# A change to a kernel

A Trainium2 kernel in Tile. Each change is traced through the code before it is run; then its result is given, and at the end why.

## The inputs

From the reference program:

~~~python
D_MODEL = 1024
BATCH = 1
SEQ = 256
DEPTH = 2
HEAD_DIM = 64
MIX_WIDTH = D_MODEL
DIFF_WIDTH = MIX_WIDTH // 2
DIFF_HEADS = DIFF_WIDTH // (2 * HEAD_DIM)
SWA_WIDTH = MIX_WIDTH - DIFF_WIDTH
SWA_Q_HEADS = SWA_WIDTH // HEAD_DIM
SWA_KV_HEADS = 2
SWA_GROUP = SWA_Q_HEADS // SWA_KV_HEADS
WINDOW = 128
BLOCK = 128
D_FF = ((8 * D_MODEL // 3 + 127) // 128) * 128
ROPE_THETA = 10000.0
ALPHA = (2.0 * DEPTH) ** 0.25
BETA = (8.0 * DEPTH) ** -0.25
LN_EPS = 1e-5
RMS_EPS = 1e-5
DQ = DIFF_HEADS * 2 * HEAD_DIM
DK = DIFF_HEADS * 2 * HEAD_DIM
DV = DIFF_HEADS * 2 * HEAD_DIM
SQ = SWA_Q_HEADS * HEAD_DIM
SK = SWA_KV_HEADS * HEAD_DIM
SV = SWA_KV_HEADS * HEAD_DIM
IN_COLS = DQ + DK + DV + SQ + SK + SV
kernel_name = "hymba_diffattn_swa_macaron_deepnorm_encoder"
_drawn_inputs = setup_inputs
def setup_inputs(seed: int = 0) -> dict:
    key = jax.random.key(seed)
    ks = jax.random.split(key, 14)
    f32 = jnp.float32
    x = jax.random.normal(ks[0], (BATCH, SEQ, D_MODEL), f32)
    positions = jnp.broadcast_to(jnp.arange(SEQ, dtype=jnp.int32)[None, :], (BATCH, SEQ))
    col_scale = jnp.concatenate([
        jnp.ones((DQ + DK,), f32), jnp.full((DV,), BETA, f32),
        jnp.ones((SQ + SK,), f32), jnp.full((SV,), BETA, f32)])
    w_in = jax.random.normal(ks[1], (DEPTH, D_MODEL, IN_COLS), f32) * (D_MODEL ** -0.5) * col_scale
    w_out = jax.random.normal(ks[2], (DEPTH, MIX_WIDTH, D_MODEL), f32) * (MIX_WIDTH ** -0.5) * BETA
    diff_lambda = jax.random.normal(ks[3], (DEPTH, 4, HEAD_DIM), f32) * 0.1
    diff_subln_g = 1.0 + 0.02 * jax.random.normal(ks[4], (DEPTH, 2 * HEAD_DIM), f32)
    swa_sink = 0.5 * jax.random.normal(ks[5], (DEPTH, SWA_Q_HEADS), f32)
    ffn1_w_in = jax.random.normal(ks[6], (DEPTH, D_MODEL, 2 * D_FF), f32) * (D_MODEL ** -0.5)
    ffn1_w_out = jax.random.normal(ks[7], (DEPTH, D_FF, D_MODEL), f32) * (D_FF ** -0.5) * BETA
    ffn2_w_in = jax.random.normal(ks[8], (DEPTH, D_MODEL, 2 * D_FF), f32) * (D_MODEL ** -0.5)
    ffn2_w_out = jax.random.normal(ks[9], (DEPTH, D_FF, D_MODEL), f32) * (D_FF ** -0.5) * BETA
    ln_g = 1.0 + 0.02 * jax.random.normal(ks[10], (DEPTH, 3, D_MODEL), f32)
    ln_b = 0.02 * jax.random.normal(ks[11], (DEPTH, 3, D_MODEL), f32)
    return {"x": x, "positions": positions, "w_in": w_in, "w_out": w_out,
            "diff_lambda": diff_lambda, "diff_subln_g": diff_subln_g, "swa_sink": swa_sink,
            "ffn1_w_in": ffn1_w_in, "ffn1_w_out": ffn1_w_out,
            "ffn2_w_in": ffn2_w_in, "ffn2_w_out": ffn2_w_out,
            "ln_g": ln_g, "ln_b": ln_b}
def setup_inputs(seed=0):
    import zlib
    import numpy as np
    out = dict(_drawn_inputs(seed))
    spreads = {}
    factors = {'diff_lambda': 5.643, 'diff_subln_g': 8.0, 'swa_sink': 8.0}
    for name, (base, spread) in spreads.items():
        noise = np.random.default_rng([zlib.crc32(name.encode()), seed]).standard_normal(out[name].shape)
        drawn = base * np.exp(spread * noise) if base else spread * noise
        out[name] = __import__('jax').numpy.asarray(drawn.astype(out[name].dtype))
    for name, factor in factors.items():
        out[name] = (out[name] * factor).astype(out[name].dtype)
    return out
~~~

## The kernel

This version passes the check below.

~~~python
import math
from contextlib import ExitStack
import concourse.bass as bass
import concourse.tile as tile
from concourse import mybir
from concourse.masks import make_identity
from concourse._compat import with_exitstack
F32 = mybir.dt.float32
F32R = mybir.dt.float32r
BF16 = mybir.dt.bfloat16
I32 = mybir.dt.int32
AF = mybir.ActivationFunctionType
ALU = mybir.AluOpType
AX = mybir.AxisListType
PSUM = bass.MemoryType.PSUM
PE = mybir.EngineType.PE
P = 128
SEQ = 256
D = 1024
KT = D // P
DFF = 2816
JT = DFF // P
DEPTH = 2
HD = 64
ALPHA = (2.0 * DEPTH) ** 0.25
LN_EPS = 1e-5
RMS_EPS = 1e-5
SCALE = HD ** -0.5
NEG = -(2.0 ** 100)
MAGIC = 1.5 * 2.0 ** 23
TAIL = 7
SPLIT = 3
TCUT = 3
LOOK = 8
NB = 4
LATER = 100
WARM = 9
STR = (3, 4, 5, 6, 7, 8)
PLAN = "o o S o S S S S S"
ORDER = """
P dq 0 2; P dk 0 1; P dq 0 1; P dk 0 2; X; P dq 0 1; P dk 0 1; P dk 1 1; P dq 1 1; P dk 1 1; P dq 1 1; P dk 1 1;
P dq 1 1; P dk 1 1; P dv 1 1; P sk 0 2; P dq 1 1; P sk 1 1; T dk 0; T dq 0; P sk 1 2; P sk 0 1; T dk 1; P sq 1
1; P sk 0 1; S d 0; S d 0; T dq 1; P sk 1 1; P dv 1 1; P sq 0 1; P dv 0 1; P dv 1 1; P sq 0 1; P dv 1 1; S d 1;
S d 1; T sk 0; P sq 0 2; A 0 0; T sk 1; P dv 0 3; A 0 1; T sq 0; V 0; S s 0; A 1 0; S s 0; A 1 1; G; P sq 1 2; Y
0; P sq 1 1; V 1; O 0 2; T sq 1; O 0 2; B 0 0; S s 1; B 0 1; Y 1; W 0 0; W 0 1; S s 1; O 1 1; O 0 1; O 1 1; O 0
3; B 1 0; B 1 1; W 1 0; W 1 1; O 1 2; Z; O 1 4
"""
class Weights:
    def __init__(self, tc, pool, tmp, srcs):
        self.tc, self.nc, self.pool, self.tmp, self.srcs = tc, tc.nc, pool, tmp, srcs
        self.made = []
    def _halves(self, i, raw, nm=""):
        nc = self.nc
        n = raw.shape[-1]
        wh = self.pool.tile([P, 1024], F32R, tag="wh", name=f"wh{i}{nm}", bufs=9)
        wl = self.pool.tile([P, 1024], F32R, tag="wl", name=f"wl{i}{nm}", bufs=9)
        nc.scalar.copy(wh[:, 0:n], raw)
        nc.vector.tensor_tensor(wl[:, 0:n], raw, wh[:, 0:n].bitcast(F32), ALU.subtract)
        return [tuple(w[:, c : c + 512] for w in (wh, wl)) for c in range(0, n, 512)]
    def _make_pair(self, i):
        nc, dv = self.nc, self.nc.vector
        r0, r1, ta = (self.pool.tile([P, 1024], F32, tag="raw", name=f"raw{i}{c}", bufs=5) for c in "abt")
        for r, src in zip((r0, r1), self.srcs[i][1:]):
            nc.sync.dma_start(r, src)
        t4 = self.tmp.tile([P, 512], F32, tag="tmp", name=f"t4_{i}")
        a, b = slice(0, 512), slice(512, 1024)
        with self.tc.high_priority(-LATER):
            dv.tensor_tensor(ta[:, a], r0[:, b], r0[:, a], ALU.subtract)
            dv.tensor_tensor(ta[:, b], r0[:, b], r1[:, b], ALU.add)
            dv.tensor_tensor(r0[:, b], r1[:, b], ta[:, a], ALU.add)
            dv.tensor_tensor(t4, r1[:, a], r0[:, b], ALU.subtract)
            b21, b22 = self._halves(i, r1, "b")
            t1, t3 = self._halves(i, ta, "t")
            b11, t2 = self._halves(i, r0, "a")
            (t4,) = self._halves(i, t4, "f")
        self.made.append((b11, b21, b22, t4, t1, t2, t3))
    def _slots(self, i):
        return 4 if self.srcs[i][0] == "S" else 1
    def _make(self, i):
        nc = self.nc
        if self.srcs[i][0] == "S":
            return self._make_pair(i)
        raw = self.pool.tile([P, 1024], F32, tag="raw", name=f"raw{i}", bufs=5)
        wh = self.pool.tile([P, 1024], F32R, tag="wh", name=f"wh{i}", bufs=9)
        wl = self.pool.tile([P, 1024], F32R, tag="wl", name=f"wl{i}", bufs=9)
        n = 512 if i < 3 else 1024
        src = self.srcs[i]
        rows = src if isinstance(src, tuple) else (src,)
        for c in range(0, 1024, n):
            s = slice(c, c + n)
            for q, r in enumerate(rows):
                h = P // len(rows)
                (nc.sync if i or c else nc.scalar).dma_start(raw[q * h : (q + 1) * h, s], r[:, s])
            with self.tc.high_priority(0 if i < 3 else -LATER):
                nc.scalar.copy(wh[:, s], raw[:, s])
                nc.vector.tensor_tensor(wl[:, s], raw[:, s], wh[:, s].bitcast(F32), ALU.subtract)
        self.made.append((wh, wl))
    def upto(self, n):
        while len(self.made) < min(n, len(self.srcs)):
            self._make(len(self.made))
    def get(self, i):
        n, live = i, 0
        while n < len(self.srcs) and live + self._slots(n) <= LOOK + 1:
            live += self._slots(n)
            n += 1
        self.upto(n)
        return self.made[i]
@with_exitstack
def encoder_kernel(
    ctx: ExitStack,
    tc: tile.TileContext,
    x_tok: bass.AP,
    x_tr: bass.AP,
    pos: bass.AP,
    inv: bass.AP,
    f1_b: bass.AP,
    f1_in: bass.AP,
    f1_out: bass.AP,
    m_in: bass.AP,
    m_in2: bass.AP,
    m_out: bass.AP,
    f2_b: bass.AP,
    f2_in: bass.AP,
    f2_out: bass.AP,
    lam_v: bass.AP,
    sub_g: bass.AP,
    sink: bass.AP,
    ln_g: bass.AP,
    ln_b: bass.AP,
    out: bass.AP,
):
    nc = tc.nc
    ctx.enter_context(tc.manual_schedule(engines={PE}))
    cp = ctx.enter_context(tc.tile_pool(name="cp", bufs=1))
    wp = ctx.enter_context(tc.tile_pool(name="wp", bufs=1))
    gp = ctx.enter_context(tc.tile_pool(name="gp", bufs=11))
    xp = ctx.enter_context(tc.tile_pool(name="xp", bufs=5))
    tp = ctx.enter_context(tc.tile_pool(name="tp", bufs=7))
    sp = ctx.enter_context(tc.tile_pool(name="sp", bufs=4))
    ps = ctx.enter_context(tc.tile_pool(name="ps", bufs=8, space=PSUM))
    mm = nc.tensor.matmul
    dv = nc.vector
    singles = [k for k in range(JT) if k // 2 not in STR]
    singles, tail = singles[: len(singles) - TAIL], singles[len(singles) - TAIL :]
    plan, left, pairs = [], list(singles), list(STR)
    for u in PLAN.split():
        plan.append((u, (left if u == "o" else pairs).pop(0)))
    assert not left and not pairs
    def out_rows(w):
        row = lambda k: w[k * P : (k + 1) * P, :]
        rows = [row(k) if u == "o" else ("S", row(2 * k), row(2 * k + 1)) for u, k in plan]
        return rows + [row(k) for k in tail]
    srcs = []
    for l in range(DEPTH):
        srcs += [f1_b[l, k] for k in range(KT)]
        srcs += [f1_in[l, j, s] for j in range(JT - NB) for s in range(2)]
        srcs += out_rows(f1_out[l])
        for c in range(3):
            srcs += [m_in[l, c, q] for q in range(4)]
        srcs += [m_in2[l, q] for q in range(2)]
        srcs += [m_in[l, 3, q] for q in range(4)]
        srcs += [m_out[l, k * P : (k + 1) * P, :] for k in range(KT // 2)]
        srcs += [tuple(m_out[l, 512 + 256 * v + HD * n : 512 + 256 * v + HD * (n + 1), :] for v in range(2))
                 for n in range(KT // 2)]
        srcs += [f2_b[l, k] for k in range(KT)]
        srcs += [f2_in[l, j, s] for j in range(JT - NB) for s in range(2)]
        srcs += out_rows(f2_out[l])
    W = Weights(tc, wp, tp, srcs)
    wi = 0
    xx = cp.tile([P, KT, 2, 2, P], F32R, name="xx")
    warm = cp.tile([P, 1], F32, name="warm")
    nc.gpsimd.memset(warm, 0.0)
    nc.scalar.activation(warm, warm, AF.Silu)
    one = nc.const_aps.tensor
    wps = ps.tile([P, 512], F32, tag="b", name="wps")
    for _ in range(WARM):
        mm(wps, one(1.0, [P, P], BF16), one(1.0, [P, 512], BF16), start=True, stop=True)
    def load_xt(k0, k1):
        k = slice(k0, k1)
        xr = tp.tile([P, 2, k1 - k0, P], F32, tag="tmp", name=f"xr{k0}")
        nc.sync.dma_start(xr, x_tr[:, :, k, :])
        xv = xr.rearrange("p t k c -> p k t c")
        dv.tensor_copy(xx[:, k, 0], xv)
        dv.tensor_tensor(xx[:, k, 1], xv, xx[:, k, 0].bitcast(F32), ALU.subtract)
    for k0, k1 in ((0, 1), (1, 2), (2, 4), (4, 6), (6, 8)):
        load_xt(k0, k1)
        W.upto(k1)
    x = []
    def load_x():
        for t in range(2):
            xt = xp.tile([P, D], F32, tag="x", name=f"x_in{t}")
            nc.sync.dma_start(xt, x_tok[t * P : (t + 1) * P, :])
            x.append(xt)
    ident = cp.tile([P, P], F32, name="ident")
    make_identity(nc, ident)
    mask = cp.tile([P, 3, P], F32, name="mask")
    nc.gpsimd.memset(mask, 0.0)
    nc.gpsimd.affine_select(out=mask[:, 2, :], in_=mask[:, 2, :], compare_op=ALU.is_ge, fill=NEG,
                            base=0, pattern=[[-1, P]], channel_multiplier=1)
    nc.gpsimd.affine_select(out=mask[:, 0, :], in_=mask[:, 0, :], compare_op=ALU.is_ge, fill=NEG,
                            base=0, pattern=[[1, P]], channel_multiplier=-1)
    mask = mask.rearrange("p a b -> p (a b)")
    mhalf = cp.tile([P, 4], F32, name="mhalf")
    nc.gpsimd.memset(mhalf, -0.5)
    pos_i = cp.tile([P, 2], I32, name="pos_i")
    inv_t = cp.tile([P, 32], F32, name="inv_t")
    cos_t = cp.tile([P, 2, 2, HD], F32, name="cos_t")
    sin_t = cp.tile([P, 2, 2, HD], F32, name="sin_t")
    def rotary():
        nc.sync.dma_start(pos_i, pos)
        nc.sync.dma_start(inv_t, inv.partition_broadcast(P))
        pos_f = cp.tile([P, 2], F32, name="pos_f")
        dv.tensor_copy(pos_f, pos_i)
        rt = tp.tile([P, 7, 2, 32], F32, tag="tmp", name="rt")
        a, d2, d1, d0, n, th, r = (rt[:, i] for i in range(7))
        for t in range(2):
            dv.tensor_scalar(a[:, t, :], inv_t, pos_f[:, t : t + 1], None, ALU.mult)
        def rnd(o, i, f):
            dv.tensor_scalar(o, i, f, MAGIC, ALU.mult, ALU.add)
            dv.tensor_scalar(o, o, MAGIC, None, ALU.subtract)
        def fma(o, i, f, b):
            dv.scalar_tensor_tensor(o, i, f, b, ALU.mult, ALU.add)
        two_pi = 2.0 * math.pi
        def parts(v, e):
            hi = round(v * 2.0 ** e) / 2.0 ** e
            return hi, v - hi
        ds = ((d2, 24), (d1, 17), (d0, 10))
        rho = {}
        for d, e in ds:
            rnd(d, a, 2.0 ** -e)
            fma(a, d, -(2.0 ** e), a)
            rho[e] = _centred(e)
        fma(th, d2, rho[24], a)
        fma(th, d1, rho[17], th)
        fma(th, d0, rho[10], th)
        rnd(n, th, 1.0 / two_pi)
        pa, pb = parts(two_pi, 13)
        fma(r, n, -pa, a)
        for d, e in ds:
            fma(r, d, parts(rho[e], 13)[0], r)
        fma(r, n, -pb, r)
        for d, e in ds:
            fma(r, d, parts(rho[e], 13)[1], r)
        lim = 3.1415925
        dv.tensor_scalar(r, r, lim, -lim, ALU.min, ALU.max)
        dv.tensor_scalar(a, r, -1.0, None, ALU.mult)
        dv.tensor_tensor(a, a, r, ALU.max)
        dv.tensor_scalar(a, a, -1.0, math.pi / 2, ALU.mult, ALU.add)
        nc.scalar.activation(sin_t[:, 1, :, 32:64], r, AF.Sin)
        nc.scalar.activation(cos_t[:, 1, :, 0:32], a, AF.Sin)
        dv.tensor_copy(cos_t[:, 1, :, 32:64], cos_t[:, 1, :, 0:32])
        dv.tensor_scalar(sin_t[:, 1, :, 0:32], sin_t[:, 1, :, 32:64], -1.0, None, ALU.mult)
        for tab in (cos_t, sin_t):
            dv.tensor_scalar(tab[:, 0], tab[:, 1], SCALE, None, ALU.mult)
    def load_gb(l, n):
        gt = wp.tile([P, D], F32, tag="lng", name=f"lng{l}{n}")
        nc.sync.dma_start(gt, ln_g[l, n].partition_broadcast(P))
        bt = wp.tile([P, D], F32, tag="lnb", name=f"lnb{l}{n}")
        nc.sync.dma_start(bt, ln_b[l, n].partition_broadcast(P))
        return gt, bt
    def to_xt(src, t, nm, hs=(0, 1), gain=None):
        with tc.high_priority():
            for h in hs:
                tr = ps.tile([P, 4, P], F32, tag="b", name=f"tr_{nm}{t}{h}")
                for i in range(4):
                    c = (4 * h + i) * P
                    nc.tensor.transpose(tr[:, i, :], src[:, c : c + P], ident)
                dh = xx[:, 4 * h : 4 * h + 4, 0, t, :]
                dl = xx[:, 4 * h : 4 * h + 4, 1, t, :]
                if gain is None:
                    nc.scalar.copy(dh, tr)
                    dv.tensor_tensor(dl, tr, dh.bitcast(F32), ALU.subtract)
                else:
                    nc.scalar.mul(dh, tr, gain)
                    dv.scalar_tensor_tensor(dl, tr, gain, dh.bitcast(F32), ALU.mult, ALU.subtract)
    def layer_norm(acc, t, c, gb, nm, last=False):
        with tc.high_priority():
            z = xp.tile([P, D], F32, tag="x", name=f"x_{nm}{t}")
            st = sp.tile([P, len(acc), 6], F32, tag="st", name=f"st_{nm}{t}")
            for i, (s, a, *_) in enumerate(acc):
                dv.scalar_tensor_tensor(z[:, s], a, c / ALPHA, x[t][:, s], ALU.mult, ALU.add)
                dv.bn_stats(st[:, i, :], z[:, s])
            mv = sp.tile([P, 2], F32, tag="mv", name=f"mv_{nm}{t}")
            dv.bn_aggr(mv, st.rearrange("p a b -> p (a b)"))
            rs = sp.tile([P, 1], F32, tag="rs", name=f"rs_{nm}{t}")
            dv.tensor_scalar(rs, mv[:, 1:2], LN_EPS / (ALPHA * ALPHA), None, ALU.add)
            nc.gpsimd.tensor_tensor(rs, rs, mhalf[:, 0:1], ALU.pow)
            for h in range(2):
                s = slice(512 * h, 512 * h + 512)
                dv.scalar_tensor_tensor(z[:, s], z[:, s], mv[:, 0:1], gb[0][:, s], ALU.subtract, ALU.mult)
            for i, (a, b) in enumerate(((0, 512), (512, 768), (768, 1024)) if last and t else ((0, 512), (512, 1024))):
                s = slice(a, b)
                dv.scalar_tensor_tensor(z[:, s], z[:, s], rs, gb[1][:, s], ALU.mult, ALU.add)
                if last:
                    (nc.scalar if i == 2 else nc.sync).dma_start(out[t * P : (t + 1) * P, s], z[:, s])
        x[t] = z
    def ffn(l, n, last=False):
        nonlocal wi
        nm = f"{l}{n}"
        gs = [gp.tile([P, 2, 2, SEQ], F32R, tag="g", name=f"g_{nm}_{q}") for q in range(JT // 2)]
        def first(ts, mid=None):
            hp = [[ps.tile([P, 512], F32, tag="b", name=f"hb_{nm}_{t}{s}") for s in range(2)] for t in ts]
            for k in range(KT):
                wh, wl = W.get(wi + k)
                parts = ((0, wh, 0), (0, wl, 1), (1, wh, 2))
                if wi + k < 3:
                    todo = [(t, hb, parts[e], s) for s in range(2) for e in (0, 2, 1) for t, hb in zip(ts, hp)]
                elif wi == 0 and k < KT - 1:
                    todo = [(t, hb, parts[e], s) for e in (0, 2, 1) for t, hb in zip(ts, hp) for s in range(2)]
                else:
                    todo = [(t, hb, p, s) for t, hb in zip(ts, hp) for p in parts for s in range(2)]
                for t, hb, (g, ww, e), s in todo:
                    mm(hb[s], xx[:, k, g, t, :], ww[:, 512 * s : 512 * s + 512],
                       start=(k == 0 and e == 0), stop=(k == KT - 1 and e == 2))
                if k == KT - 3 and mid is not None:
                    mid()
            out = []
            for t, hb in zip(ts, hp):
                sg = tp.tile([P, 512], F32, tag="tmp", name=f"sgb_{nm}_{t}")
                nc.scalar.activation(sg, hb[0], AF.Silu)
                gv = tp.tile([P, 512], F32, tag="tmp", name=f"gvb_{nm}_{t}")
                dv.tensor_tensor(gv, sg, hb[1], ALU.mult)
                out.append(gv)
            return out
        def first_t(gv, t):
            tr = ps.tile([P, 4, P], F32, tag="b", name=f"trg_{nm}{t}")
            for i in range(4):
                nc.tensor.transpose(tr[:, i, :], gv[:, i * P : (i + 1) * P], ident)
            for q in range(2):
                a = slice(t * P, (t + 1) * P)
                dh = gs[q][:, :, 0, a]
                nc.scalar.copy(dh, tr[:, 2 * q : 2 * q + 2, :])
                dv.tensor_tensor(gs[q][:, :, 1, a], tr[:, 2 * q : 2 * q + 2, :], dh.bitcast(F32), ALU.subtract)
        def col(*js, flip=False):
            nonlocal wi
            ts = []
            for j in js:
                hs = [ps.tile([P, 2, SEQ], F32, tag="b", name=f"h{'gu'[s]}_{nm}_{j}") for s in range(2)]
                tl = tp.tile([P, 2, SEQ], F32, tag="tl", name=f"tl_{nm}_{j}", bufs=2)
                ws = [W.get(wi), W.get(wi + 1)]
                wi += 2
                ts.append((j, hs, tl, ws))
            def wide(hs, ws, s):
                for k in range(KT):
                    mm(hs[s], ws[s][0][:, k * P : (k + 1) * P], xx[:, k], start=(k == 0 and not flip),
                       stop=(k == KT - 1 and flip), skip_group_check=flip)
            def narrow(hs, ws, s):
                for k in range(KT):
                    mm(hs[s][:, 1, :], ws[s][1][:, k * P : (k + 1) * P], xx[:, k, 0], start=(k == 0 and flip),
                       stop=(k == KT - 1 and not flip), skip_group_check=flip)
            one, two = (narrow, wide) if flip else (wide, narrow)
            for j, hs, tl, ws in ts:
                for s in range(2):
                    one(hs, ws, s)
            for j, hs, tl, ws in ts:
                for s in range(2):
                    two(hs, ws, s)
                    nc.scalar.copy(tl[:, s], hs[s][:, 1, :])
                    dv.tensor_tensor(tl[:, s], hs[s][:, 0, :], tl[:, s], ALU.add)
                nc.scalar.activation(tl[:, 0], tl[:, 0], AF.Silu)
                gv = tl[:, 1]
                dv.tensor_tensor(gv, tl[:, 0], gv, ALU.mult)
                q, jj = divmod(j, 2)
                n = P if q in STR and jj == 0 else SEQ
                nc.scalar.copy(gs[q][:, jj, 0, 0:n], gv[:, 0:n])
                dv.tensor_tensor(gs[q][:, jj, 1, 0:n], gv[:, 0:n], gs[q][:, jj, 0, 0:n].bitcast(F32), ALU.subtract)
                if q in STR and jj:
                    sums(q, ts[0][2][:, 1], gv)
        sm = {}
        def sums(q, g0, g1):
            f = tp.tile([P, 4, P], F32, tag="tmp", name=f"sf_{nm}_{q}")
            if STR.index(q) < 3:
                s = xp.tile([P, 2, 4, P], F32R, tag="x", name=f"s_{nm}_{q}")
                sh, sl = s[:, 0], s[:, 1]
            else:
                sh, sl = (tp.tile([P, 4, P], F32R, tag="tmp", name=f"s{c}_{nm}_{q}") for c in "hl")
            a11, a21, a12, a22 = g0[:, 0:P], g0[:, P:SEQ], g1[:, 0:P], g1[:, P:SEQ]
            dv.tensor_tensor(f[:, 0], a21, a22, ALU.subtract)
            dv.tensor_tensor(f[:, 1], a11, f[:, 0], ALU.subtract)
            dv.tensor_tensor(f[:, 2], a21, a11, ALU.subtract)
            dv.tensor_tensor(f[:, 3], a12, f[:, 1], ALU.subtract)
            nc.scalar.copy(sh, f)
            dv.tensor_tensor(sl, f, sh.bitcast(F32), ALU.subtract)
            sm[q] = sh, sl
        first_x = l == 0 and n == 0
        if first_x:
            g0, g1 = first((0, 1))
        else:
            (g0,) = first((0,), lambda: to_xt(x[1], 1, f"x{nm}"))
            (g1,) = first((1,))
        wi += KT
        if not first_x:
            first_t(g0, 0)
        col(NB)
        if first_x:
            first_t(g0, 0)
        first_t(g1, 1)
        for j in (NB + 1, *range(NB + 2, JT, 2)):
            col(*((j,) if j == NB + 1 else (j, j + 1)), flip=(j % 4 == 0 or j == NB + 1))
            if first_x and j == NB + 2:
                load_x()
                rotary()
            if j == JT - 6:
                gb = load_gb(l, n)
                if n == 0:
                    load_mix(l)
        k0, k1 = singles[0], tail[-1]
        kl = tail[-SPLIT]
        acc = [[(slice(512 * h, 512 * h + 512), ps.tile([P, 512], F32, tag="b", name=f"acc_{nm}_{t}{h}"),
                 k0, tail[-SPLIT - 1] if last and t and h else k1) for h in range(2)] for t in range(2)]
        fin = acc[1]
        def step(k, w, t, todo):
            wh, wl = w
            q, kk = divmod(k, 2)
            gh = gs[q][:, kk, 0, t * P : (t + 1) * P]
            gl = gs[q][:, kk, 1, t * P : (t + 1) * P]
            for g, ww, e in ((gh, wh, 0), (gh, wl, 1), (gl, wh, 2)):
                for s, a, ka, kb in todo:
                    mm(a, g, ww[:, s], start=(k == ka and e == 0), stop=(k == kb and e == 2))
        pp = {}
        def pair(q, w, first, final):
            b11, b21, b22, t4, t1, t2, t3 = w
            if first:
                for c in (5, 7, 1, 6):
                    pp[c] = ps.tile([P, 512], F32, tag="b", name=f"pp_{nm}_{c}")
            sh, sl = sm[q]
            blk = lambda kk, t: [gs[q][:, kk, e, t * P : (t + 1) * P] for e in range(2)]
            smb = lambda c: (sh[:, c], sl[:, c])
            s1, s2, s3, s4 = (smb(c) for c in range(4))
            for o, (ah, al), (bh, bl) in (
                (acc[0][0][1], blk(1, 0), b21),
                (acc[0][1][1], s4, b22),
                (pp[5], s1, t1),
                (pp[7], s3, t3),
                (pp[1], blk(0, 0), b11),
                (pp[6], s2, t2),
                (acc[1][0][1], blk(1, 1), t4),
            ):
                own = any(o is p for p in pp.values())
                for e, (g, ww) in enumerate(((ah, bh), (ah, bl), (al, bh))):
                    mm(o, g, ww, start=(own and first and e == 0), stop=(own and final and e == 2))
        for u, k in plan:
            w = W.get(wi)
            wi += 1
            if u == "S":
                pair(k, w, k == STR[0], k == STR[-1])
            else:
                for t in range(2):
                    step(k, w, t, acc[t])
        v = tp.tile([P, 512], F32, tag="tmp", name=f"v_{nm}")
        c = 0.5 / ALPHA
        lo, hi = slice(0, 512), slice(512, 1024)
        add = lambda xs, p: dv.scalar_tensor_tensor(xs, p, c, xs, ALU.mult, ALU.add)
        nc.scalar.copy(v, pp[1])
        add(x[0][:, lo], pp[1])
        dv.tensor_tensor(v, pp[6], v, ALU.add)
        u5 = tp.tile([P, 512], F32, tag="tmp", name=f"u_{nm}")
        dv.tensor_tensor(u5, pp[5], v, ALU.add)
        add(x[0][:, hi], u5)
        dv.tensor_tensor(v, pp[7], v, ALU.add)
        add(x[1][:, lo], v)
        dv.tensor_tensor(v, pp[5], v, ALU.add)
        add(x[1][:, hi], v)
        ws = []
        for k in tail:
            ws.append(W.get(wi))
            wi += 1
            step(k, ws[-1], 0, acc[0])
        layer_norm(acc[0], 0, 0.5, gb, nm, last)
        if last:
            fin = [acc[1][0]] + [(slice(o, o + 256), ps.tile([P, 256], F32, tag="b", name=f"acc_{nm}_1{o}"),
                                  kl, k1) for o in (512, 768)]
        todo = [(i, acc[1]) for i in range(TAIL - SPLIT)]
        todo += [(i, [c]) for c in fin for i in range(TAIL - SPLIT, TAIL)]
        for n_, (i, cs) in enumerate(todo):
            if n_ == len(todo) - TCUT and not last:
                to_xt(x[0], 0, f"y{nm}")
            step(tail[i], ws[i], 1, cs)
            if last and cs is acc[1] and i == TAIL - SPLIT - 1:
                s, a = acc[1][1][:2]
                dv.scalar_tensor_tensor(x[1][:, s], a, 0.5 / ALPHA, x[1][:, s], ALU.mult, ALU.add)
        layer_norm(fin, 1, 0.5, gb, nm, last)
    mixc = {}
    def load_mix(l):
        lv = sp.tile([P, 4, HD], F32, tag="lv", name=f"lv{l}", bufs=1)
        nc.sync.dma_start(lv, lam_v[l].partition_broadcast(P))
        gsb = sp.tile([P, 1], F32, tag="gsb", name=f"gsb{l}", bufs=1)
        nc.sync.dma_start(gsb, sub_g[l].rearrange("(p o) -> p o", o=1))
        snk = sp.tile([P, 8], F32, tag="snk", name=f"snk{l}", bufs=1)
        nc.sync.dma_start(snk, sink[l].partition_broadcast(P))
        mixc[l] = (lv, gsb, snk)
    def mixer(l):
        nonlocal wi
        lam_init = 0.8 - 0.6 * math.exp(-0.3 * l)
        lv, gsb, snk = mixc[l]
        lp = sp.tile([P, 2, HD], F32, tag="lp", name=f"lp{l}", bufs=1)
        lvv = lv.rearrange("p (a b) d -> p a b d", a=2)
        dv.tensor_tensor(lp, lvv[:, :, 0, :], lvv[:, :, 1, :], ALU.mult)
        ls = sp.tile([P, 2], F32, tag="ls", name=f"ls{l}", bufs=1)
        dv.tensor_reduce(ls, lp, AX.X, ALU.add)
        le = sp.tile([P, 2], F32, tag="le", name=f"le{l}", bufs=1)
        nlam = sp.tile([P, 1], F32, tag="nlam", name=f"nlam{l}", bufs=1)
        dv.tensor_scalar(gsb, gsb, 1.0 - lam_init, None, ALU.mult)
        qT = [gp.tile([P, 4, SEQ], F32R, tag="g", name=f"dqT{l}{i}") for i in range(2)]
        kT = [gp.tile([P, 4, SEQ], F32R, tag="g", name=f"dkT{l}{i}") for i in range(2)]
        sqT = [gp.tile([P, 4, SEQ], F32R, tag="g", name=f"sqT{l}{i}") for i in range(2)]
        sk2 = gp.tile([P, 2, SEQ], F32R, tag="g", name=f"skT{l}")
        skT = [sk2[:, i : i + 1, :] for i in range(2)]
        vs = sp.tile([P, 2, P], F32, tag="vs", name=f"vs{l}", bufs=1)
        vd = gp.tile([P, 2, 4 * P], F32, tag="g", name=f"vd{l}")
        def proj(w0, npc, t, nm):
            cols = 512 if npc == 4 else 256
            per = 1024 // cols
            pt = ps.tile([P, 512], F32, tag="b", name=f"pj_{l}_{nm}{t}")
            def part(k0):
                for k in (k0, k0 + 1):
                    wh, wl = W.get(w0 + k // per)
                    s = slice((k % per) * cols, (k % per) * cols + cols)
                    o = pt[:, 0:cols]
                    mm(o, xx[:, k, 0, t, :], wh[:, s], start=(k == 0), stop=False)
                    mm(o, xx[:, k, 0, t, :], wl[:, s], start=False, stop=False)
                    mm(o, xx[:, k, 1, t, :], wh[:, s], start=False, stop=(k == KT - 1))
            return pt, [lambda k=k: part(k) for k in range(0, KT, 2)]
        def rope_(pt, nh, t, nm, perm=False):
            w = nh * HD
            src = pt[:, 0:w].rearrange("p (h d) -> p h d", d=HD)
            m1 = tp.tile([P, 512], F32, tag="tmp", name=f"m1_{l}_{nm}{t}")
            m2 = tp.tile([P, 512], F32, tag="tmp", name=f"m2_{l}_{nm}{t}")
            r = tp.tile([P, 512], F32, tag="tmp", name=f"r_{l}_{nm}{t}")
            m1v = m1[:, 0:w].rearrange("p (h d) -> p h d", d=HD)
            m2v = m2[:, 0:w].rearrange("p (h d) -> p h d", d=HD)
            tab = int(nm[-1] == "k")
            c = cos_t[:, tab, t : t + 1, :].to_broadcast([P, nh, HD])
            dv.tensor_tensor(m1v, src, c, ALU.mult)
            sn = sin_t[:, tab, t : t + 1, :].to_broadcast([P, nh, HD]).rearrange("p h (x d) -> p h x d", x=2)
            dv.tensor_tensor(m2v.rearrange("p h (x d) -> p h x d", x=2),
                             src.rearrange("p h (x d) -> p h x d", x=2)[:, :, ::-1, :], sn, ALU.mult)
            if perm:
                pv = "p (kv i d) -> p kv i d"
                ro = r[:, 0:w].rearrange("p (i kv d) -> p kv i d", kv=2, d=HD)
                dv.tensor_tensor(ro, m1[:, 0:w].rearrange(pv, kv=2, d=HD), m2[:, 0:w].rearrange(pv, kv=2, d=HD), ALU.add)
            else:
                dv.tensor_tensor(r[:, 0:w], m1[:, 0:w], m2[:, 0:w], ALU.add)
            return r
        def rope(*a):
            with tc.high_priority():
                return rope_(*a)
        def transp(r, n, dst, t, nm):
            tr = ps.tile([P, 4, P], F32, tag="b", name=f"tq_{l}_{nm}{t}")
            for i in range(n):
                nc.tensor.transpose(tr[:, i, :], r[:, i * P : (i + 1) * P], ident)
            a = slice(t * P, (t + 1) * P)
            nc.scalar.copy(dst[0][:, :, a], tr[:, 0:n, :])
            dv.tensor_tensor(dst[1][:, :, a], tr[:, 0:n, :], dst[0][:, :, a].bitcast(F32), ALU.subtract)
        def qk(os, q, k, h, kh, qt):
            b = slice(qt * P, (qt + 1) * P)
            for i, (m, n) in enumerate(((0, 0), (0, 1), (1, 0))):
                for c, o in enumerate(os):
                    a = slice(64 * c, 64 * c + 64)
                    mm(o, q[m][a, h, b], k[n][a, kh, :], start=(i == 0), stop=(i == 2))
        def diff_scores(qt, u):
            nm = f"{l}{qt}{u}"
            with tc.high_priority():
                sc = [ps.tile([P, 2, SEQ], F32, tag="b", name=f"sd{nm}{c}") for c in range(2)]
                for i in range(2):
                    qk([s[:, i, :] for s in sc], qT, kT, 2 * u + i, 2 * u + i, qt)
                mx = sp.tile([P, 4], F32, tag="mx", name=f"mxd{nm}")
                for c in range(2):
                    dv.tensor_reduce(mx[:, 2 * c : 2 * c + 2], sc[c], AX.X, ALU.max, negate=True)
                e = gp.tile([P, 2, 2, SEQ], F32, tag="g", name=f"ed{nm}")
                den = sp.tile([P, 4], F32, tag="den", name=f"dd{nm}", bufs=8)
                for c in range(2):
                    for i in range(2):
                        q = 2 * c + i
                        nc.scalar.activation(e[:, c, i, :], sc[c][:, i, :], AF.Exp, bias=mx[:, q : q + 1],
                                             accum_out=den[:, q : q + 1])
                rc = sp.tile([P, 2], F32, tag="rc", name=f"rd{nm}", bufs=8)
                dv.reciprocal(rc, den[:, 2:4])
                wt = sp.tile([P, 2], F32, tag="wt", name=f"wt{nm}")
                dv.scalar_tensor_tensor(wt, den[:, 0:2], nlam, rc, ALU.mult, ALU.mult)
                ep = sp.tile([P, 2], F32, tag="ep", name=f"ep{nm}", bufs=8)
                dv.scalar_tensor_tensor(ep, den[:, 0:2], RMS_EPS, den[:, 0:2], ALU.mult, ALU.mult)
                for i in range(2):
                    dv.scalar_tensor_tensor(e[:, 0, i, :], e[:, 1, i, :], wt[:, i : i + 1], e[:, 0, i, :], ALU.mult, ALU.add)
            return e, ep
        def swa_scores(qt, u):
            nm = f"{l}{qt}{u}"
            with tc.high_priority():
                sc = [ps.tile([P, 2, SEQ], F32, tag="b", name=f"ss{nm}{v}") for v in range(2)]
                for i in range(2):
                    qk([s[:, i, :] for s in sc], sqT, skT, 2 * u + i, 0, qt)
                mx = sp.tile([P, 4], F32, tag="mx", name=f"mxs{nm}")
                sk = snk.rearrange("p (v u i) -> p u v i", v=2, u=2)[:, u]
                for i in range(2):
                    for v in range(2):
                        q = 2 * v + i
                        dv.tensor_tensor_reduce(sc[v][:, i, :], sc[v][:, i, :], mask[:, (1 - qt) * P : (3 - qt) * P], 1.0, sk[:, v, i : i + 1],
                                                ALU.add, ALU.max, mx[:, q : q + 1])
                mx2 = mx.rearrange("p (v i) -> p v i", v=2)
                es = sp.tile([P, 4], F32, tag="es", name=f"es{nm}")
                es2 = es.rearrange("p (v i) -> p v i", v=2)
                dv.tensor_tensor(es2, sk, mx2, ALU.subtract)
                dv.tensor_scalar(mx, mx, -1.0, None, ALU.mult)
                nc.scalar.activation(es, es, AF.Exp)
                e = gp.tile([P, 2, 2, SEQ], F32, tag="g", name=f"esw{nm}")
                den = sp.tile([P, 4], F32, tag="den", name=f"ds{nm}", bufs=8)
                for i in range(2):
                    for v in range(2):
                        q = 2 * v + i
                        nc.scalar.activation(e[:, v, i, :], sc[v][:, i, :], AF.Exp, bias=mx[:, q : q + 1],
                                             accum_out=den[:, q : q + 1])
                rc = sp.tile([P, 4], F32, tag="rc", name=f"rs{nm}", bufs=8)
                dv.tensor_tensor(rc, den, es, ALU.add)
                dv.reciprocal(rc, rc)
                for i in range(2):
                    for v in range(2):
                        q = 2 * v + i
                        dv.tensor_scalar(e[:, v, i, :], e[:, v, i, :], rc[:, q : q + 1], None, ALU.mult)
            return e
        def trans_p(e0, e1, nm):
            tr = ps.tile([P, 2, 2, P], F32, tag="b", name=f"tp{nm}")
            for i, ee in enumerate((e0, e1)):
                for k in range(2):
                    nc.tensor.transpose(tr[:, i, k, :], ee[:, k * P : (k + 1) * P], ident)
            pT = tp.tile([P, 2, 2, P], F32, tag="tmp", name=f"pT{nm}")
            nc.scalar.copy(pT, tr)
            return pT
        def diff_pv(qt, units, pTs, y):
            with tc.high_priority():
                o = ps.tile([P, 4, P], F32, tag="b", name=f"od{l}{qt}")
                sq = sp.tile([P, 4], F32, tag="sq", name=f"sq{l}{qt}")
                f = sp.tile([P, 4], F32, tag="f", name=f"f{l}{qt}")
                for u in range(2):
                    for i in range(2):
                        hd = 2 * u + i
                        for k in range(2):
                            mm(o[:, hd, :], pTs[u][:, i, k, :], vd[:, k, hd * P : (hd + 1) * P], start=(k == 0), stop=(k == 1))
                for hd in range(4):
                    jk = tp.tile([P, P], F32, tag="jk", name=f"jk{l}{qt}{hd}", bufs=1)
                    nc.scalar.activation(jk, o[:, hd, :], AF.Square, accum_out=sq[:, hd : hd + 1])
                for u in range(2):
                    w = slice(2 * u, 2 * u + 2)
                    dv.scalar_tensor_tensor(f[:, w], sq[:, w], 1.0 / (2 * HD), units[u][1], ALU.mult, ALU.add)
                nc.gpsimd.tensor_tensor(f, f, mhalf, ALU.pow)
                for hd in range(4):
                    nc.scalar.mul(y[:, hd * P : (hd + 1) * P], o[:, hd, :], f[:, hd : hd + 1])
        def swa_pv(qt, units):
            o = ps.tile([P, 4, P], F32, tag="b", name=f"os{l}{qt}")
            pTs = {}
            def tr_(u):
                for v in range(2):
                    e = units[u]
                    pTs[u, v] = trans_p(e[:, v, 0, :], e[:, v, 1, :], f"s{l}{qt}{u}{v}")
            def mm_(u):
                for k in range(2):
                    for v in range(2):
                        a = slice(v * HD, (v + 1) * HD)
                        mm(o[a, 2 * u : 2 * u + 2, :], vs[:, k, a], pTs[u, v][:, :, k, :], start=(k == 0), stop=(k == 1))
            def part(op, n):
                with tc.high_priority():
                    if op == "B":
                        tr_(n)
                    else:
                        mm_(n)
                    if op == "W" and n == 1:
                        dh = xx[:, 4:8, 0, qt, :]
                        nc.scalar.copy(dh, o)
                        dv.tensor_tensor(xx[:, 4:8, 1, qt, :], o, dh.bitcast(F32), ALU.subtract)
            return part
        wq, wk, wv, wsk, wsq, wo = wi, wi + 4, wi + 8, wi + 12, wi + 14, wi + 18
        wi += 26
        nc.scalar.activation(le, ls, AF.Exp)
        dv.tensor_tensor(nlam, le[:, 1:2], le[:, 0:1], ALU.subtract)
        dv.tensor_scalar(nlam, nlam, lam_init, None, ALU.subtract)
        y = [xp.tile([P, D], F32, tag="x", name=f"y{l}{t}") for t in range(2)]
        w0 = {"dq": wq, "dk": wk, "dv": wv, "sk": wsk, "sq": wsq}
        dst = {"dq": (qT, 4), "dk": (kT, 4), "sk": (skT, 1), "sq": (sqT, 4)}
        pj, r, units, pTs, sw, acc, done = {}, {}, {}, {}, {}, {}, {}
        def do_p(nm, t, c):
            if (nm, t) not in pj:
                pj[nm, t] = proj(w0[nm], 2 if nm == "sk" else 4, t, nm)
            pt, parts = pj[nm, t]
            for _ in range(c):
                parts.pop(0)()
            if parts:
                return
            if nm == "dv":
                nc.scalar.copy(vd[:, t, :], pt)
            else:
                r[nm, t] = rope(pt, 2 if nm == "sk" else 8, t, nm, nm == "sq")
            if nm == "sk":
                nc.scalar.copy(vs[:, t, :], pt[:, P : 2 * P])
        def do_s(k, q):
            u = units.setdefault((k, q), [])
            u.append((diff_scores if k == "d" else swa_scores)(q, len(u)))
        def do_a(q, u):
            e, _ = units["d", q][u]
            with tc.high_priority():
                pTs.setdefault(q, {})[u] = (trans_p(e[:, 0, 0, :], e[:, 0, 1, :], f"d{l}{q}{u}"))
        def do_w(op, q, n):
            if q not in sw:
                sw[q] = swa_pv(q, units["s", q])
            sw[q](op, n)
        def do_o(t, c):
            if t not in acc:
                acc[t] = [ps.tile([P, 512], F32, tag="b", name=f"ao{l}{t}{h}") for h in range(2)]
            for k in range(done.get(t, 0), done.get(t, 0) + c):
                wh, wl = W.get(wo + k)
                for g, ww, e in ((0, wh, 0), (0, wl, 1), (1, wh, 2)):
                    for h in range(2):
                        s = slice(512 * h, 512 * h + 512)
                        mm(acc[t][h], xx[:, k, g, t, :], ww[:, s], start=(k == 0 and e == 0), stop=(k == KT - 1 and e == 2))
            done[t] = done.get(t, 0) + c
            if done[t] == KT:
                layer_norm([(slice(512 * h, 512 * h + 512), acc[t][h]) for h in range(2)], t, 1.0, gbs[0], f"{l}1")
        gbs = []
        heads = ("dq", "dk", "dv", "sk", "sq")
        log = []
        for tok in ORDER.split(";"):
            op, *ar = tok.split()
            ar = [int(v) if v.isdigit() else v for v in ar]
            full = lambda nm, t: sum(v[3] for v in log if v[:3] == ("P", nm, t)) == 4
            num = lambda *v: log.count(v)
            rows = lambda t: sum(v[2] for v in log if v[:2] == ("O", t))
            if op == "P":
                ok = ar[1] == 0 or num("X")
            elif op == "T":
                ok = full(*ar)
            elif op == "S":
                a = ar[0] if ar[0] == "d" else "s"
                ok = num("T", a + "k", 0) and num("T", a + "k", 1) and num("T", a + "q", ar[1])
            elif op == "A":
                ok = num("S", "d", ar[0]) > ar[1]
            elif op == "V":
                ok = num("A", ar[0], 0) and num("A", ar[0], 1) and full("dv", 0) and full("dv", 1)
            elif op == "B":
                ok = num("S", "s", ar[0]) > ar[1]
            elif op == "W":
                ok = num("B", ar[0], ar[1]) and (ar[1] == 0 or num("W", ar[0], 0) and all(full(nm, ar[0]) for nm in heads)) and full("sk", 0) and full("sk", 1)
            elif op == "Y":
                ok = all(full(nm, ar[0]) for nm in heads) and num("V", ar[0])
            elif op == "O":
                ok = num("Y", ar[0]) and num("G") and (rows(ar[0]) + ar[1] <= 4 or num("W", ar[0], 1))
            elif op == "Z":
                ok = rows(0) == KT
            else:
                ok = True
            if not ok:
                raise ValueError(f"out of order: {tok}")
            log.append((op, *ar))
            if op == "P":
                do_p(*ar)
            elif op == "T":
                nm, t = ar
                transp(r[nm, t], dst[nm][1], dst[nm][0], t, nm)
            elif op == "X":
                to_xt(x[1], 1, f"m{l}")
            elif op == "Z":
                to_xt(x[0], 0, f"z{l}")
            elif op == "S":
                do_s(*ar)
            elif op == "A":
                do_a(*ar)
            elif op == "V":
                diff_pv(ar[0], units["d", ar[0]], pTs[ar[0]], y[ar[0]])
            elif op in ("B", "W"):
                do_w(op, *ar)
            elif op == "Y":
                to_xt(y[ar[0]], ar[0], f"y{l}", (0,), gsb)
            elif op == "O":
                do_o(*ar)
            elif op == "G":
                gbs.append(load_gb(l, 1))
    for l in range(DEPTH):
        ffn(l, 0)
        mixer(l)
        ffn(l, 2, last=(l == DEPTH - 1))
def _centred(e):
    from decimal import Decimal, getcontext
    getcontext().prec = 60
    tp = 2 * Decimal("3.14159265358979323846264338327950288419716939937510582097494459")
    r = Decimal(2 ** e) % tp
    if r > tp / 2:
        r -= tp
    return float(r)
def kernel(**inputs):
    import numpy as _np
    import concourse.bacc as _bacc
    import concourse.tile as _tile
    from concourse import mybir as _mybir
    from concourse.bass_utils import run_bass_kernel_spmd as _run
    def a(n):
        return _np.asarray(inputs[n])
    x = a("x").reshape(SEQ, D)
    def ffn_in(w):
        w = w.reshape(DEPTH, KT, P, 2, JT, P)
        first = w[:, :, :, :, :NB].reshape(DEPTH, KT, P, 2 * NB * P)
        rest = w[:, :, :, :, NB:].transpose(0, 4, 3, 2, 1, 5).reshape(DEPTH, JT - NB, 2, P, KT * P)
        return first, rest
    f1_b, f1_in = ffn_in(a("ffn1_w_in"))
    f2_b, f2_in = ffn_in(a("ffn2_w_in"))
    w_in = a("w_in")
    m_in = w_in[:, :, :2048].reshape(DEPTH, 4, 2, P, 4, 512).transpose(0, 4, 1, 3, 2, 5).reshape(DEPTH, 4, 4, P, 1024)
    m_in2 = w_in[:, :, 2048:].reshape(DEPTH, 2, 4, P, 256).transpose(0, 1, 3, 2, 4).reshape(DEPTH, 2, P, 1024)
    inv = _np.power(_np.float32(10000.0), -_np.arange(0, HD, 2, dtype=_np.float32) / _np.float32(HD)).astype(_np.float32)
    ins = [
        ("x_tok", x),
        ("x_tr", x.reshape(2, P, KT, P).transpose(3, 0, 2, 1)),
        ("pos", a("positions").reshape(2, P).T),
        ("inv", inv),
        ("f1_b", f1_b),
        ("f1_in", f1_in),
        ("f1_out", a("ffn1_w_out")),
        ("m_in", m_in),
        ("m_in2", m_in2),
        ("m_out", a("w_out")),
        ("f2_b", f2_b),
        ("f2_in", f2_in),
        ("f2_out", a("ffn2_w_out")),
        ("lam_v", a("diff_lambda")),
        ("sub_g", a("diff_subln_g")),
        ("sink", a("swa_sink")),
        ("ln_g", a("ln_g")),
        ("ln_b", a("ln_b")),
    ]
    nc = _bacc.Bacc("TRN2", target_bir_lowering=False, num_devices=1)
    arrays, args = {}, []
    for name, v in ins:
        v = _np.ascontiguousarray(v)
        arrays[f"in_{name}_dram"] = v
        args.append(nc.dram_tensor(f"in_{name}_dram", v.shape, _mybir.dt.from_np(v.dtype), kind="ExternalInput").ap())
    args.append(nc.dram_tensor("out_0_dram", (SEQ, D), F32, kind="ExternalOutput").ap())
    with _tile.TileContext(nc) as tc:
        encoder_kernel(tc, *args)
    r = _run(nc, [arrays], core_ids=[0])
    return r.results[0]["out_0_dram"].reshape(1, SEQ, D)
~~~

## The check

Each version is built for the chip and then run in the instruction-level simulator with its race detector on. The run must end, and the outputs must be finite and agree with the reference within bounds. A version can fail by a data race, a semaphore race, a deadlock, NaN or inf, wrong values, a read of memory that it has not written, or a refusal by the build. The simulator fills memory that was never written with NaN and refuses most reads of bytes that still belong to an earlier tile. Tile gives a tile its slot at its first write; tiles of one tag take their slots in the order in which the code first writes them, while other ready work may be reordered; a deadlock over slots is found when the kernel is built.

## Change 1, to the kernel above

~~~diff
--- before.py
+++ after.py
@@ -35,8 +35,8 @@
 NB = 4
 LATER = 100
 WARM = 9
-STR = (3, 4, 5, 6, 7, 8)
-PLAN = "o o S o S S S S S"
+STR = (2, 3, 4, 5, 6, 7, 8)
+PLAN = "o S S S S S S S"
 ORDER = """
 P dq 0 2; P dk 0 1; P dq 0 1; P dk 0 2; X; P dq 0 1; P dk 0 1; P dk 1 1; P dq 1 1; P dk 1 1; P dq 1 1; P dk 1 1;
 P dq 1 1; P dk 1 1; P dv 1 1; P sk 0 2; P dq 1 1; P sk 1 1; T dk 0; T dq 0; P sk 1 2; P sk 0 1; T dk 1; P sq 1
@@ -74,12 +74,25 @@
             b11, t2 = self._halves(i, r0, "a")
             (t4,) = self._halves(i, t4, "f")
         self.made.append((b11, b21, b22, t4, t1, t2, t3))
+    def _make_added(self, i):
+        nc, src = self.nc, self.srcs[i][1]
+        raw = self.pool.tile([P, 1024], F32, tag="raw", name=f"raw{i}", bufs=5)
+        wh = self.pool.tile([P, 1024], F32R, tag="wh", name=f"wh{i}", bufs=9)
+        wl = self.pool.tile([P, 1024], F32R, tag="wl", name=f"wl{i}", bufs=9)
+        nc.sync.dma_start(raw, src)
+        with self.tc.high_priority(-LATER):
+            nc.scalar.copy(wh, raw)
+            nc.scalar.mul(wl.bitcast(F32), wh.bitcast(F32), -1.0)
+            nc.gpsimd.dma_start(wl.bitcast(F32), src, accum_op=ALU.add)
+        self.made.append((wh, wl))
     def _slots(self, i):
         return 4 if self.srcs[i][0] == "S" else 1
     def _make(self, i):
         nc = self.nc
         if self.srcs[i][0] == "S":
             return self._make_pair(i)
+        if self.srcs[i][0] == "A":
+            return self._make_added(i)
         raw = self.pool.tile([P, 1024], F32, tag="raw", name=f"raw{i}", bufs=5)
         wh = self.pool.tile([P, 1024], F32R, tag="wh", name=f"wh{i}", bufs=9)
         wl = self.pool.tile([P, 1024], F32R, tag="wl", name=f"wl{i}", bufs=9)
@@ -148,8 +161,8 @@
     assert not left and not pairs
     def out_rows(w):
         row = lambda k: w[k * P : (k + 1) * P, :]
-        rows = [row(k) if u == "o" else ("S", row(2 * k), row(2 * k + 1)) for u, k in plan]
-        return rows + [row(k) for k in tail]
+        rows = [("A", row(k)) if u == "o" else ("S", row(2 * k), row(2 * k + 1)) for u, k in plan]
+        return rows + [("A", row(k)) for k in tail]
     srcs = []
     for l in range(DEPTH):
         srcs += [f1_b[l, k] for k in range(KT)]
~~~

### Trace

1. Hunks in order.
 - `STR` goes from six pairs to seven (adds q=2). `PLAN` goes from three "o" and six "S" to one "o" and seven "S".
 - `_make_added`: tags "raw" (5 slots), "wh" and "wl" (9 each). It issues a sync DMA, two ScalarE writes, and a gpsimd accumulating DMA into `wl`.
 - `_make`: dispatches on "A".
 - `out_rows`: single rows and tail rows become `("A", row)`.
 - Touched indirectly: `sums` (pool `xp` tag "x", 5 slots; pool `tp` tag "tmp", 7 slots), `col`, `step`, `pair` and the tail.

2. Does the plan still parse? `singles` holds k with k//2 outside 2..8: 0, 1, 2, 3, 18, 19, 20, 21, which is 8 values. With `TAIL = 7`, `singles` becomes [0] and `tail` [1, 2, 3, 18, 19, 20, 21]. `PLAN` pops one "o" and pairs 2..8, so `assert not left and not pairs` holds. Rows covered: 0, then 4..17, then the seven of the tail, 22 in all.

3. Are the accumulators started before the pairs add to them? `k0 = singles[0]` is 0 and the first unit is "o". `step(0, ...)` for both t has `start` true at e == 0, so all four `acc` tiles are opened. `pair(2)` then opens the four `pp` tiles, since `k == STR[0]`, and `STR[-1]` = 8 closes them. The PSUM count is 4 + 4 = 8 banks, within `bufs=8`. This closes.

4. Which gate blocks does pair q=2 need? In `col`, `n = P if q in STR and jj == 0`, so j=4 now writes only token columns 0..127 of `gs[2]`. `pair` reads blk(1,0), blk(0,0) and blk(1,1), never blk(0,1). Every block it reads has been written.

5. Which tiles feed the sums for q=2? The calls are `col(NB)`, that is `col(4)`, and then the loop `(NB + 1, *range(NB + 2, JT, 2))` with `col(5)` alone, then (6,7), (8,9) and so on up to (20,21). The sum call is `sums(q, ts[0][2][:, 1], gv)`.
 - For (6,7), `ts[0]` is j=6, as intended.
 - For `col(5)`, `ts` has the one entry j=5, and q, jj = 2, 1, so the call fires with g0 and g1 both the gate of j=5.
 - The blocks a11 and a21 that should come from j=4 then come from j=5. s1 = a21 - a22 is exactly 0, and the other sums are wrong too.
 - The products with `t1`, `t2`, `t3` and `b22` are therefore wrong for k=4 and 5, in all four feed-forward layers. This is a finite, large error if the kernel ever runs.

6. Where do the sums live? `if STR.index(q) < 3` puts q=2, 3, 4 in `xp`. The values x[0], x[1] and three `s` tiles make 5, equal to `bufs=5`. In the first layer `load_x()` comes after `col(6,7)`, so the order is s2, s3, x_in0, x_in1, s4, still 5. The `xp` count closes.

7. The others, q=5, 6, 7, 8, take `tp.tile([P, 4, P], F32R, tag="tmp")` twice each. Before the change only three pairs took this branch: 6 held tiles plus one `f`, exactly 7. By hand now, with 7 slots of "tmp":
 - q=5 in `col(10, 11)`: f5, sh5, sl5. After `sl` is written, f5 is free; 2 held.
 - q=6 in `col(12, 13)`: 4 held.
 - q=7 in `col(14, 15)`: f7 takes slot 5, sh7 and sl7 take 6 and 7, then f7 frees; 6 held.
 - q=8 in `col(16, 17)`: f8 takes the seventh slot. `nc.scalar.copy(sh, f)` first-writes sh8, which needs an eighth. f8 cannot go, because that copy and the `sl` subtraction read it.

8. Can one of the six held tiles be released to let sh8 in? Their only readers are the matmuls in `pair(q, ...)`, through `sh, sl = sm[q]`. The earliest is `pair(5)`. TensorE is under `manual_schedule(engines={PE})`, so `pair(5)` is issued after pairs 2, 3 and 4. Could TensorE reach it while sh8 waits?
 - `pair(2)` multiplies by `t4`, whose halves come from `t4 = self.tmp.tile([P, 512], F32, tag="tmp", ...)`. `W` was built with `tp` as `tmp`, so this is the same tag.
 - When is that tile written in code order? At the last `get` of `col(16, 17)`, index (17,1) costs 1 and the eight sources of j=18..21 cost 8, total 9 = `LOOK + 1`. The lookahead stops before the "A" row and the pair.
 - `get` for (18,0) and (18,1) adds nothing costing 4. At (20,0) the sum is 4 columns + 1 row + 4 = 9, so pair 2 is made there. That follows `sums(8, ...)` in the code.
 - Slots of one tag go out in the order of first writes, so t4 of pair 2 stands behind sh8 and sl8.

9. The cycle: sh8 waits for a slot held by sh5 or a later tile; sh5 is released by `pair(5)`; `pair(5)` follows `pair(2)` on TensorE; `pair(2)` waits for its t4, which stands behind sh8. Reordering other ready ScalarE or VectorE work frees no "tmp" slot. Older tmp tiles such as `rt`, `sgb` and `gvb` have finished by then and do not change the count. The first feed-forward layer already meets this, on every schedule.

10. The added DMA path, briefly. `nc.scalar.mul(wl..., -1.0)` writes -wh over all 1024 columns before `accum_op=ALU.add` adds the source, giving raw - wh, the same residual. The Trainium skill's DMA page allows accumulation only from GpSimd (SWDGE), and this is issued on gpsimd, with equal dtypes. It also warns that an accumulate must wait for other accesses of its bytes. All accesses go through tile `wl`, whose dependencies are tracked, so the write, accumulate and matmul are ordered.

11. Is `wl`, written through an F32 view and read as F32R, legal? Every other F32R operand here is written as F32R. The printed lines do not decide whether a check of the builder objects, so no verdict rests on it.

12. Ranking. The slot cycle of steps 7 to 9 is certain and should be met while the kernel is built. The wrong g0 of step 5 would only show in a run. The F32 view of step 11 stays a lesser possibility. The forecast is a deadlock over the "tmp" slots.

Verdict before the run: it deadlocks (chance of passing: 2 in 100).

### Result

The version deadlocked.

~~~text
DeadlockException: Deadlock detected!
Tile lng01_2738 (needed by I-2739, InstDMACopy from kernel.py::270) is waiting for a slot of tag 'lng' of pool 'wp' (bufs=1); all of that tag's slots are held by lng00_1246.
Tile lnb01_2740 (needed by I-2741, InstDMACopy from kernel.py::272) is waiting for a slot of tag 'lnb' of pool 'wp' (bufs=1); all of that tag's slots are held by lnb00_1248.
Tile gsb1_5987 (needed by I-5988, InstDMACopy from kernel.py::501) is waiting for a slot of tag 'gsb' of pool 'sp' (bufs=1); all of that tag's slots are held by gsb0_1252.
Tile snk1_5989 (needed by I-5990, InstDMACopy from kernel.py::503) is waiting for a slot of tag 'snk' of pool 'sp' (bufs=1); all of that tag's slots are held by snk0_1254.
Tile nlam1_6760 (needed by I-6772, InstTensorTensor from kernel.py::686) is waiting for a slot of tag 'nlam' of pool 'sp' (bufs=1); all of that tag's slots are held by nlam0_2025.
Tile sh_00_8_1238 (needed by I-1244, InstTensorCopy from kernel.py::395) is waiting for a slot of tag 'tmp' of pool 'tp' (bufs=7); all of that tag's slots are held by sf_00_8_1237, sh_00_5_881, sh_00_6_1000, sh_00_7_1119, sl_00_5_882, sl_00_6_1001, sl_00_7_1120.
Tile raw47a_1528 (needed by I-1531, InstDMACopy from kernel.py::64) is waiting for a slot of tag 'raw' of pool 'wp' (bufs=5); all of that tag's slots are held by raw45a_1352, raw45b_1353, raw46a_1465, raw46b_1466, raw46t_1467.
If the tiles on a line above must be live at the same time, raise bufs= for their tag or give some of them another tag.
  line 846, in kernel: with _tile.TileContext(nc) as tc:
~~~

## Trying a fix

Steps 7 to 9 found it: `sh_00_8` waits for a "tmp" slot, the 7 being `sf_00_8` plus `sh` and `sl` of pairs 5, 6 and 7. Step 5's wrong `g0` needs mending too. The eighth pair of halves needs room outside "tmp"; `gs` has unread blocks.

~~~diff
--- before.py
+++ after.py
@@ -378,13 +378,16 @@
                 nc.scalar.copy(gs[q][:, jj, 0, 0:n], gv[:, 0:n])
                 dv.tensor_tensor(gs[q][:, jj, 1, 0:n], gv[:, 0:n], gs[q][:, jj, 0, 0:n].bitcast(F32), ALU.subtract)
+                gates[j] = gv
                 if q in STR and jj:
-                    sums(q, ts[0][2][:, 1], gv)
+                    sums(q, gates[j - 1], gv)
         sm = {}
+        gates = {}
         def sums(q, g0, g1):
             f = tp.tile([P, 4, P], F32, tag="tmp", name=f"sf_{nm}_{q}")
+            spare = STR.index(q) == 6
             if STR.index(q) < 3:
                 s = xp.tile([P, 2, 4, P], F32R, tag="x", name=f"s_{nm}_{q}")
                 sh, sl = s[:, 0], s[:, 1]
-            else:
+            elif not spare:
                 sh, sl = (tp.tile([P, 4, P], F32R, tag="tmp", name=f"s{c}_{nm}_{q}") for c in "hl")
             a11, a21, a12, a22 = g0[:, 0:P], g0[:, P:SEQ], g1[:, 0:P], g1[:, P:SEQ]
@@ -393,7 +396,13 @@
             dv.tensor_tensor(f[:, 2], a21, a11, ALU.subtract)
             dv.tensor_tensor(f[:, 3], a12, f[:, 1], ALU.subtract)
-            nc.scalar.copy(sh, f)
-            dv.tensor_tensor(sl, f, sh.bitcast(F32), ALU.subtract)
-            sm[q] = sh, sl
+            if spare:
+                sm[q] = [tuple(gs[p][:, 0, e, P:SEQ] for e in range(2)) for p in STR[:4]]
+                for c, (h, lo) in enumerate(sm[q]):
+                    nc.scalar.copy(h, f[:, c])
+                    dv.tensor_tensor(lo, f[:, c], h.bitcast(F32), ALU.subtract)
+            else:
+                nc.scalar.copy(sh, f)
+                dv.tensor_tensor(sl, f, sh.bitcast(F32), ALU.subtract)
+                sm[q] = [(sh[:, c], sl[:, c]) for c in range(4)]
         first_x = l == 0 and n == 0
         if first_x:
@@ -437,8 +446,6 @@
                 for c in (5, 7, 1, 6):
                     pp[c] = ps.tile([P, 512], F32, tag="b", name=f"pp_{nm}_{c}")
-            sh, sl = sm[q]
             blk = lambda kk, t: [gs[q][:, kk, e, t * P : (t + 1) * P] for e in range(2)]
-            smb = lambda c: (sh[:, c], sl[:, c])
-            s1, s2, s3, s4 = (smb(c) for c in range(4))
+            s1, s2, s3, s4 = sm[q]
             for o, (ah, al), (bh, bl) in (
                 (acc[0][0][1], blk(1, 0), b21),
~~~

Six held halves and `sf_00_8` fill the 7 "tmp" slots; the last pair's four sums go into token columns 128..255 of the even gate of pairs 2 to 5, which nothing else writes or reads. No pool grows. `gates` keeps j=4's gate for pair 2, with 2 "tl" slots enough. The hidden risk is the F32 view of `wl` that an F32R matmul reads, or the accumulating DMA itself, so a refusal remains possible. Chance of passing: 66 in 100.

The patched version was refused by the build.

~~~text
DOES NOT COMPILE: [INTERNAL_ERROR] [NCC_INLA001] Unhandled exception with message: === BIR verification failed ===
Reason: Instruction output is consumed by FP32r matmult I-1497 but is not rounded to FP32r
Instruction: I-1268
Opcode: Activation
Instruction Source: (Activation: I-1268)Source Kernel "kernel:"File "kernel.py",line 85
Output index: 0
Argument AP:
Access Pattern: [[1024,128],[1,1024]]
Offset: 0
Memory Location: {wl44_1265}@SB<0,115072>(128x4096)#Internal DebugInfo: <wl44_1265||[128, 1024]>
[cut]
~~~

### A second try, on top of the first

The deadlock of the first try is gone; a fault that it hid now shows. The build refuses Activation I-1268, which writes `wl44`, because FP32r matmult I-1497 consumes an output not rounded to FP32r. Index 44 is 8 + 36: the first "A" row after the blocks of `f1_b` and `f1_in`. The writer is `nc.scalar.mul(wl.bitcast(F32), ...)`, set off by `_make_added`; every other "wl" writer has an F32R output. The message is cut. The accumulating DMA on the next line writes `wl` through the same F32 view, so it has the same slip. A repair can let the DMA accumulate in plain F32 and give the matmul only a rounded tile. `raw` is F32 and unused after the `wh` copy, so it can hold the sum, and one ScalarE copy rounds it into `wl`.

~~~diff
--- before.py
+++ after.py
@@ -83,6 +83,7 @@
         with self.tc.high_priority(-LATER):
             nc.scalar.copy(wh, raw)
-            nc.scalar.mul(wl.bitcast(F32), wh.bitcast(F32), -1.0)
-            nc.gpsimd.dma_start(wl.bitcast(F32), src, accum_op=ALU.add)
+            nc.scalar.mul(raw, wh.bitcast(F32), -1.0)
+            nc.gpsimd.dma_start(raw, src, accum_op=ALU.add)
+            nc.scalar.copy(wl, raw)
         self.made.append((wh, wl))
     def _slots(self, i):
~~~

`wl` now has one writer, with an F32R output, and `raw` holds -wh and then raw - wh, so the residual is the one the subtraction gave. The copy, negation, accumulate and final copy follow each other on one tracked tile. Each "A" row keeps its "raw" slot longer, but nothing later is needed to free it. No space is added. What remains open is how the build and simulator treat an accumulating DMA, and the values of seven pairs. Chance of passing: 84 in 100.

The patched version passed the check.

The pass confirms the whole patch in the simulator; no chip ran it. It cures both faults that the build reported and keeps seven pairs and the accumulating DMA, giving up the accumulation directly in `wl`, for one more ScalarE copy. Not tested alone: `gates`, and whether the DMA's F32 view was also refusable. "The eighth pair of halves" is the seventh pair's. "Every other "wl" writer has an F32R output" is false by that DMA, which the second try names only afterwards. "The deadlock of the first try" is the deadlock of change 1, which the first try removed.

## Why change 1 failed

Two rules decide the case.

The first is that slots of one tag are given in the code order of first writes, as the stated check says. The six-entry `STR` kept to it: three pairs used "tmp", with a peak of 2 + 2 + 1 + 2 = 7, so the slots sufficed without help from a pair matmul.

The second comes from the refusal by the build: an Activation output that an FP32r matmul consumes must be rounded to FP32r by the instruction that writes it. The `wl` halves made before the change came from a `tensor_tensor` with an F32R output. The F32 view in `_make_added` took that away, and the deadlock hid it.

On a chip. The build stops while the instructions are being ordered, so no program exists and nothing reaches a chip.

The trace in hindsight. The forecast of a deadlock was right and by the true cause. Steps 7 to 9 decided it.

Step 8 is false in "Their only readers are the matmuls in `pair(q, ...)`": each `sh` is also read by the subtraction that writes `sl`. That read has finished by then, so the release point stands.

The fault of step 5 was never shown by a run. The patched version mends it by keeping each gate in `gates`. Step 11 raised the right doubt and left it open; once the deadlock was gone, the build refused the F32 view of `wl`.

To carry over. When a list of paired blocks grows, recount how many pairs fall past a fixed cut such as `STR.index(q) < 3`, add the temporary that is live beside them, and check whether the matmul that frees them first needs a later tile of the same tag. Then check that each tile that an F32R matmul reads is written with an F32R output.
